# Expert loop of the mixture-of-experts stage: the token gather for a later expert is issued earlier on TensorE, with a separate buffer for the gathered block and matching reordering on ScalarE and VectorE

A Trainium2 kernel in raw Bass, reviewed for correctness before it was run.

## The reference

~~~python
import jax, jax.numpy as jnp
from jax import lax
import numpy as np
D_MODEL = 1024
BATCH = 1
SEQ = 256
DEPTH = 1
CHUNK = 64
Q_BLOCK = 128
RWKV_WIDTH = D_MODEL // 2
RWKV_HEAD = 64
RWKV_HEADS = RWKV_WIDTH // RWKV_HEAD
DECAY_LORA = 64
AAA_LORA = 64
GATE_LORA = 128
DIFF_WIDTH = D_MODEL - RWKV_WIDTH
DIFF_HEAD = 64
DIFF_HEADS = DIFF_WIDTH // (2 * DIFF_HEAD)
MEM_LEN = 256
XATTN_HEADS = 4
XATTN_HEAD = D_MODEL // XATTN_HEADS
N_EXPERTS = 32
TOP_K = 4
D_FF = D_MODEL
SWIGLU_LIMIT = 7.0
SWIGLU_ALPHA = 1.702
MOE_BLOCK = 256
NORM_EPS = 1e-5
GN_EPS = 64e-5
RWKV_COL_SIZES = (RWKV_WIDTH, RWKV_WIDTH, RWKV_WIDTH, DECAY_LORA, AAA_LORA, GATE_LORA)
SHIFT_COLS = sum(RWKV_COL_SIZES)
IN_COLS = SHIFT_COLS + 3 * DIFF_WIDTH
kernel_name = "hybrid_rwkv7_diffattn_moe_block"
def rms_norm(x, g):
    xf = x.astype(jnp.float32)
    y = xf * lax.rsqrt(jnp.mean(xf * xf, axis=-1, keepdims=True) + NORM_EPS)
    return (y * g.astype(jnp.float32)).astype(x.dtype)
def token_shift(p):
    return jnp.pad(p, ((0, 0), (1, 0), (0, 0)))[:, :-1]
def split_cols(p, sizes):
    idx = np.cumsum(sizes)[:-1].tolist()
    return jnp.split(p, idx, axis=-1)
def rwkv7_group(p, mu, w0, w2, a0, a2, g2, k_k, k_a, r_k, lnx_g, lnx_b):
    B, T, _ = p.shape
    H, N = RWKV_HEADS, RWKV_HEAD
    p = p + (token_shift(p) - p) * mu
    r, k, v, wd, ad, gd = split_cols(p, RWKV_COL_SIZES)
    w = -jax.nn.softplus(-(w0 + jnp.tanh(wd) @ w2)) - 0.5
    decay = jnp.exp(-jnp.exp(w.astype(jnp.float32)))
    a = jax.nn.sigmoid(a0 + ad @ a2)
    g = jax.nn.sigmoid(gd) @ g2
    kk = (k * k_k).reshape(B, T, H, N).astype(jnp.float32)
    kk = kk / jnp.maximum(jnp.sqrt(jnp.sum(kk * kk, axis=-1, keepdims=True)), 1e-12)
    k = k * (1.0 + (a - 1.0) * k_a)
    hs = lambda t: jnp.moveaxis(t.reshape(B, T, H, N).astype(jnp.float32), 1, 0)
    rh, kh, vh, ah = hs(r), hs(k), hs(v), hs(a)
    xs = (rh, hs(decay), kh, vh, jnp.moveaxis(kk, 1, 0), ah)
    def step(S, inp):
        rt, wt, kt, vt, kkt, at = inp
        sa = jnp.einsum('bhvk,bhk->bhv', S, -kkt)
        S = S * wt[:, :, None, :] + sa[..., None] * (kkt * at)[:, :, None, :] + vt[..., None] * kt[:, :, None, :]
        return S, jnp.einsum('bhvk,bhk->bhv', S, rt)
    S0 = jnp.zeros((B, H, N, N), jnp.float32)
    _, y = lax.scan(step, S0, xs)
    mean = jnp.mean(y, axis=-1, keepdims=True)
    var = jnp.mean(jnp.square(y - mean), axis=-1, keepdims=True)
    yn = ((y - mean) * lax.rsqrt(var + GN_EPS)).reshape(T, B, H * N)
    yn = yn * lnx_g.astype(jnp.float32) + lnx_b.astype(jnp.float32)
    yn = jnp.moveaxis(yn, 0, 1).reshape(B, T, H, N)
    bonus = jnp.sum(jnp.moveaxis(rh * kh, 0, 1) * r_k.astype(jnp.float32), axis=-1, keepdims=True) * jnp.moveaxis(vh, 0, 1)
    out = (yn + bonus).reshape(B, T, H * N).astype(p.dtype) * g
    return out
def diff_attn_group(q, k, v, lam_q1, lam_k1, lam_q2, lam_k2, subln_g, lambda_init):
    B, T, _ = q.shape
    H, d = DIFF_HEADS, DIFF_HEAD
    NB = T // Q_BLOCK
    qh = jnp.transpose(q.reshape(B, T, H, 2, d), (0, 2, 3, 1, 4))
    kh = jnp.transpose(k.reshape(B, T, H, 2, d), (0, 2, 3, 1, 4))
    vh = jnp.transpose(v.reshape(B, T, H, 2 * d), (0, 2, 1, 3))
    lam = (jnp.exp(jnp.sum(lam_q1.astype(jnp.float32) * lam_k1.astype(jnp.float32)))
           - jnp.exp(jnp.sum(lam_q2.astype(jnp.float32) * lam_k2.astype(jnp.float32))) + lambda_init)
    scale = d ** -0.5
    qb = jnp.moveaxis(qh.reshape(B, H, 2, NB, Q_BLOCK, d), 3, 0)
    k_chunk = jnp.arange(T) // CHUNK
    def block(args):
        qi, bi = args
        s = jnp.einsum('bhcqd,bhckd->bhcqk', qi, kh).astype(jnp.float32) * scale
        q_chunk = (bi * Q_BLOCK + jnp.arange(Q_BLOCK)) // CHUNK
        allowed = k_chunk[None, :] <= q_chunk[:, None]
        s = jnp.where(allowed, s, -1e30)
        pr = jax.nn.softmax(s, axis=-1)
        attn = pr[:, :, 0] - lam * pr[:, :, 1]
        return jnp.einsum('bhqk,bhkd->bhqd', attn.astype(vh.dtype), vh)
    o = lax.map(block, (qb, jnp.arange(NB)))
    o = jnp.moveaxis(o, 0, 2).reshape(B, H, T, 2 * d)
    o = rms_norm(o, subln_g) * (1.0 - lambda_init)
    return jnp.transpose(o, (0, 2, 1, 3)).reshape(B, T, H * 2 * d)
def cross_attn(hn, memn, wq, wkv, wo):
    B, T, _ = hn.shape
    q = (hn @ wq).reshape(B, T, XATTN_HEADS, XATTN_HEAD)
    kv = memn @ wkv
    km, vm = jnp.split(kv, 2, axis=-1)
    km = km.reshape(B, MEM_LEN, XATTN_HEADS, XATTN_HEAD)
    vm = vm.reshape(B, MEM_LEN, XATTN_HEADS, XATTN_HEAD)
    s = jnp.einsum('bqhd,bkhd->bhqk', q, km).astype(jnp.float32) * (XATTN_HEAD ** -0.5)
    pr = jax.nn.softmax(s, axis=-1).astype(vm.dtype)
    o = jnp.einsum('bhqk,bkhd->bqhd', pr, vm).reshape(B, T, D_MODEL)
    return o @ wo
def moe(xn, router_w, router_b, w1, b1, w2, b2):
    B, T, D = xn.shape
    N = B * T
    xf = xn.reshape(N, D)
    logits = (xf @ router_w + router_b).astype(jnp.float32)
    top_v, top_i = lax.top_k(logits, TOP_K)
    gates = jax.nn.softmax(top_v, axis=-1).astype(xn.dtype)
    M = N * TOP_K
    flat_e = top_i.reshape(M).astype(jnp.int32)
    flat_tok = jnp.repeat(jnp.arange(N, dtype=jnp.int32), TOP_K)
    flat_g = gates.reshape(M)
    order = jnp.argsort(flat_e, stable=True)
    sorted_e = flat_e[order]
    counts = jnp.bincount(flat_e, length=N_EXPERTS).astype(jnp.int32)
    offsets = jnp.cumsum(counts) - counts
    padded_counts = ((counts + MOE_BLOCK - 1) // MOE_BLOCK) * MOE_BLOCK
    padded_end = jnp.cumsum(padded_counts)
    padded_off = padded_end - padded_counts
    dest = padded_off[sorted_e] + (jnp.arange(M, dtype=jnp.int32) - offsets[sorted_e])
    P = M + N_EXPERTS * MOE_BLOCK
    NBLK = P // MOE_BLOCK
    row_tok = jnp.full((P,), N, jnp.int32).at[dest].set(flat_tok[order])
    row_g = jnp.zeros((P,), xn.dtype).at[dest].set(flat_g[order])
    block_start = jnp.arange(NBLK, dtype=jnp.int32) * MOE_BLOCK
    block_e = jnp.minimum(jnp.sum(block_start[:, None] >= padded_end[None, :], axis=1), N_EXPERTS - 1)
    x_pad = jnp.concatenate([xf, jnp.zeros((1, D), xf.dtype)], axis=0)
    xin = x_pad[row_tok].reshape(NBLK, MOE_BLOCK, D)
    def expert_block(args):
        xb, e = args
        h = xb @ w1[e] + b1[e]
        gate, lin = jnp.split(h, 2, axis=-1)
        gate = jnp.minimum(gate, SWIGLU_LIMIT)
        lin = jnp.clip(lin, -SWIGLU_LIMIT, SWIGLU_LIMIT)
        act = gate * jax.nn.sigmoid(SWIGLU_ALPHA * gate) * (lin + 1.0)
        return act @ w2[e] + b2[e]
    yb = lax.map(expert_block, (xin, block_e)).reshape(P, D) * row_g[:, None]
    y = jax.ops.segment_sum(yb, row_tok, num_segments=N + 1)[:N]
    return y.reshape(B, T, D)
def setup_inputs(seed: int = 0) -> dict:
    key = jax.random.key(seed)
    ks = iter(jax.random.split(key, 40))
    L, D, E, F = DEPTH, D_MODEL, N_EXPERTS, D_FF
    nrm = lambda shape, s: jax.random.normal(next(ks), shape, jnp.float32) * s
    ratio = jnp.linspace(0.0, 1.0, RWKV_WIDTH, dtype=jnp.float32)
    return {
        "x": nrm((BATCH, SEQ, D), 1.0),
        "mem": nrm((BATCH, MEM_LEN, D), 1.0),
        "norm1_g": 1.0 + nrm((L, D), 0.02),
        "w_in": nrm((L, D, IN_COLS), D ** -0.5),
        "mu_shift": jax.random.uniform(next(ks), (L, SHIFT_COLS), jnp.float32),
        "w0": (-6.5 + 5.0 * ratio ** 0.9)[None, :] + nrm((L, RWKV_WIDTH), 0.1),
        "w2": nrm((L, DECAY_LORA, RWKV_WIDTH), 0.1 * DECAY_LORA ** -0.5),
        "a0": nrm((L, RWKV_WIDTH), 0.1),
        "a2": nrm((L, AAA_LORA, RWKV_WIDTH), AAA_LORA ** -0.5),
        "g2": nrm((L, GATE_LORA, RWKV_WIDTH), GATE_LORA ** -0.5),
        "k_k": 0.85 + nrm((L, RWKV_WIDTH), 0.02),
        "k_a": 1.0 + nrm((L, RWKV_WIDTH), 0.02),
        "r_k": nrm((L, RWKV_HEADS, RWKV_HEAD), 0.1),
        "lnx_g": 1.0 + nrm((L, RWKV_WIDTH), 0.02),
        "lnx_b": nrm((L, RWKV_WIDTH), 0.02),
        "lam_q1": nrm((L, DIFF_HEAD), 0.1),
        "lam_k1": nrm((L, DIFF_HEAD), 0.1),
        "lam_q2": nrm((L, DIFF_HEAD), 0.1),
        "lam_k2": nrm((L, DIFF_HEAD), 0.1),
        "subln_g": 1.0 + nrm((L, 2 * DIFF_HEAD), 0.02),
        "w_out": nrm((L, D, D), D ** -0.5),
        "norm2_g": 1.0 + nrm((L, D), 0.02),
        "mem_norm_g": 1.0 + nrm((L, D), 0.02),
        "wq_x": nrm((L, D, D), D ** -0.5),
        "wkv_x": nrm((L, D, 2 * D), D ** -0.5),
        "wo_x": nrm((L, D, D), D ** -0.5),
        "norm3_g": 1.0 + nrm((L, D), 0.02),
        "router_w": nrm((L, D, E), D ** -0.5),
        "router_b": nrm((L, E), 0.01),
        "moe_w1": nrm((L, E, D, 2 * F), D ** -0.5),
        "moe_b1": nrm((L, E, 2 * F), 0.01),
        "moe_w2": nrm((L, E, F, D), F ** -0.5),
        "moe_b2": nrm((L, E, D), 0.01),
        "final_g": 1.0 + nrm((D,), 0.02),
    }
def reference(x, mem, norm1_g, w_in, mu_shift, w0, w2, a0, a2, g2, k_k, k_a, r_k, lnx_g, lnx_b,
              lam_q1, lam_k1, lam_q2, lam_k2, subln_g, w_out, norm2_g, mem_norm_g, wq_x, wkv_x, wo_x,
              norm3_g, router_w, router_b, moe_w1, moe_b1, moe_w2, moe_b2, final_g):
    h = x
    for i in range(DEPTH):
        lambda_init = 0.8 - 0.6 * float(np.exp(-0.3 * i))
        xn = rms_norm(h, norm1_g[i])
        proj = xn @ w_in[i]
        p_rwkv = proj[..., :SHIFT_COLS]
        q_d, k_d, v_d = split_cols(proj[..., SHIFT_COLS:], (DIFF_WIDTH, DIFF_WIDTH, DIFF_WIDTH))
        y_rwkv = rwkv7_group(p_rwkv, mu_shift[i], w0[i], w2[i], a0[i], a2[i], g2[i],
                             k_k[i], k_a[i], r_k[i], lnx_g[i], lnx_b[i])
        y_diff = diff_attn_group(q_d, k_d, v_d, lam_q1[i], lam_k1[i], lam_q2[i], lam_k2[i],
                                 subln_g[i], lambda_init)
        h = h + jnp.concatenate([y_rwkv, y_diff], axis=-1) @ w_out[i]
        h = h + cross_attn(rms_norm(h, norm2_g[i]), rms_norm(mem, mem_norm_g[i]), wq_x[i], wkv_x[i], wo_x[i])
        h = h + moe(rms_norm(h, norm3_g[i]), router_w[i], router_b[i], moe_w1[i], moe_b1[i], moe_w2[i], moe_b2[i])
    return rms_norm(h, final_g)
_drawn_inputs = setup_inputs
def setup_inputs(seed=0):
    import zlib
    import numpy as np
    out = dict(_drawn_inputs(seed))
    spreads = {}
    factors = {'w2': 4.234,
     'k_k': 4.781,
     'k_a': 2.906,
     'lnx_g': 2.67,
     'norm2_g': 5.141,
     'mem_norm_g': 4.244,
     'moe_b1': 38.543,
     'moe_b2': 44.625,
     'final_g': 8.089,
     'norm3_g': 3.971,
     'router_b': 8.0}
    for name, (base, spread) in spreads.items():
        noise = np.random.default_rng([zlib.crc32(name.encode()), seed]).standard_normal(out[name].shape)
        drawn = base * np.exp(spread * noise) if base else spread * noise
        out[name] = __import__('jax').numpy.asarray(drawn.astype(out[name].dtype))
    for name, factor in factors.items():
        out[name] = (out[name] * factor).astype(out[name].dtype)
    return out
~~~

## The kernel before

This version passed the check below.

Parts that the change does not touch are left out, as marked.

~~~python
import itertools
from contextlib import ExitStack
import concourse.bass as bass
from concourse import mybir
F32 = mybir.dt.float32
BF16 = mybir.dt.bfloat16
I32 = mybir.dt.int32
U32 = mybir.dt.uint32
ALU = mybir.AluOpType
ACT = mybir.ActivationFunctionType
AX = mybir.AxisListType
P = 128
T = 256
NT = T // P
D = 1024
KC = D // P
RW = 512
NH = 8
NP = NH // 2
HD = 64
SHIFT = 3 * RW + 64 + 64 + 128
DH = 4
XH = 4
E = 32
CH = 32
NCH = T // CH
SUB = 16
F = 1024
TOPK = 4
EPS = 1e-5
GN_EPS = 64e-5
LAMBDA_INIT = 0.8 - 0.6
XSCALE = (D // XH) ** -0.5
DSCALE = 64 ** -0.5
NEG_EXP_HALF = -0.6065306597126334
UNSCALED = (2, 3, 6)
SLOT = 2048
RING = 12
PRE = 3
UNIT = 4 * SLOT
SLOTS = 6
SCRATCH = 1024
PER = 3
UNITS_ALL = PER * E
TURN = 2
TURNS = E // TURN
PARTED = (SLOTS, SLOTS + 2)
PAIR = 2 * PER
PAIR_ORDER = ((0, 0), (0, 1), (1, 0), (1, 1), (0, 2), (1, 2))
WCOL = 256
BLK = 64
PASSES = T // BLK
ROWS = [("norm1_g", KC), ("mu_shift", SHIFT // P), ("w0", 4), ("a0", 4), ("k_k", 4), ("k_a", 4), ("r_k", 4),
        ("lnx_g", 4), ("lnx_b", 4), ("norm2_g", KC), ("mem_norm_g", KC), ("norm3_g", KC), ("subln_g", 1)]
ROW = {}
NROWS = 0
# ... lines 57 to 59 left out
PRE_CHUNKS = {}
# ... lines 61 to 65 left out
ORDER = list(PRE_CHUNKS)
FIRST_PIECES = (slice(0, 1), slice(1, 2), slice(2, 4), slice(4, 6), slice(6, 8))
def program(nc, a, out):
    with ExitStack() as ctx:
        def sb(name, shape, dt=F32):
            return ctx.enter_context(nc.sbuf_tensor(name, shape, dt))
        sems = {}
        def sem(name):
            if name not in sems:
                sems[name] = ctx.enter_context(nc.semaphore(name))
            return sems[name]
        ring = sb("ring", [P, RING, SLOT])
        NF = 25088
        arena = sb("arena", [P, NF])
        ps = ctx.enter_context(nc.psum_tensor("ps", [P, 8, 512], F32))
# ... lines 81 to 113 left out
        AR = cut(AR0, NP, NT, 2, P)
        BT, KT = cut(BT0, NP, T), cut(KT0, NP, T)
        Bd, Kd = cut(BK0, NP, T), cut(BK0 + 1024, NP, T)
        xdiag, mdiag = cut(BK0, NT, P), side(6, NT, P)
        fm = side(6, T)
        first = cut(AR0, KC, T + WCOL)
        gT = cut(GT0, NP, T)
        gx = cut(E0, KC, T)
# ... lines 122 to 127 left out
        LGMH = side(4, NT, NH, 4 * CH)
# ... lines 129 to 147 left out
        krs, kra, krb = (cut(KT0 + 256 * n, T) for n in range(3))
        odn = cut(XT0, NT, RW)
        dsq = cut(P0 + 3072, 512)
        osq, ysq = cut(XT0 + 1024, P), side(11, HD)
        squares, squares2 = cut(P0, D), cut(P0 + D, D)
        mem_squares = side(7, D)
        sd = cut(P0 + 3072, NP, HD)
        bv = rT
        qx = cut(E0, KC, T)
        x2T = cut(E0 + 2048, KC, T)
        oT = cut(E0 + 2048, KC, T)
        px = [cut(P0 + 1024 * n, 2, 2, T) for n in range(XH // 2)]
        pxT = [cut(AR0 + 1024 * n, NT, 2, T) for n in range(XH // 2)]
        x3T = cut(P0, KC, T)
        squares4 = cut(P0 + SLOT, WCOL)
        R0 = E0 + 6144
        lgT = cut(P0 + SLOT + WCOL, NT, P)
        lg = cut(R0, NT, E)
        rt = cut(R0 + 64, 64)
        rest = cut(R0 + 128, NT, E)
        ge = cut(R0 + 192, NT, E)
        mask = cut(R0 + 256, NT, E)
        gate = cut(R0 + 320, NT, E)
        queue = cut(R0 + 384, NT, E)
        onehot = cut(R0 + 960, BLK)
        b1a = cut(R0 + 448, 512)
        M0 = P0 + SLOT
        xeT, sg, yy = (cut(M0 + 512 * n, 512) for n in range(3))
        ll, xe, ac, acT = xeT, yy, sg, sg
        gg = ps[:, 4, :]
        post = cut(R0, NT, PASSES + 1, E)
        flat = lambda v: v.rearrange("p a b -> p (a b)")
        gg2, sg2, acT2 = (side(5, 3 * 512)[:, 512 * n:512 * (n + 1)] for n in range(3))
        ac2 = sg2
        units = [flat(ring[:, 4 * u:4 * u + 4, :]) for u in range(3)] + [cut(XT0, UNIT), cut(BT0, UNIT)]
        y = units[2][:, 0:NT * D].rearrange("p (i d) -> p i d", i=NT)
        ident = sb("ident", [P, P])
        extra = sb("extra", [P, SLOT])
        masks = extra[:, 0:512].rearrange("p (a b) -> p a b", a=4)
        onesbd, keep = extra[:, 512:640], extra[:, 640:896]
        hselT = extra[:, 896:896 + P]
        hsel = extra[:, 1408:1440].rearrange("p (a b) -> p a b", a=NP)
        dst_ = extra[:, 1440:1504]
        diagonal = extra[:, 1568:1696].rearrange("p (a b) -> p a b", a=4)
        tail, dec = (extra[:, 1504 + 32 * n:1536 + 32 * n].rearrange("p (a b) -> p a b", a=NP) for n in range(2))
        picks = sb("picks", [P, NT * (BLK + P)])
        sel = picks[:, 0:NT * BLK].rearrange("p (a b) -> p a b", a=NT)
        selg = picks[:, NT * BLK:].rearrange("p (a b) -> p a b", a=NT)
        iota = sb("iota", [P, P])
        tri = sb("tri", [P, P])
        ones = sb("ones", [P, P])
        identE = sb("identE", [P, E + 1])
        prm = sb("prm", [P, NROWS])
        rws = sb("rws", [P, KC, E])
        GT = rws[:, :, :].rearrange("p a b -> p (a b)")
        more = sb("more", [P, SLOT])
        fing = sb("fing", [P, D])
        aside = sb("aside", [P, 3 * WCOL])
        sixth = (extra, cut(AR0, SLOT), more, cut(P0, SLOT))
        def quarter_at(n, k):
            u = n % SLOTS
            return sixth[k][:, :] if u == SLOTS - 1 else units[u][:, k * SLOT:(k + 1) * SLOT]
        def transfers(n):
            if n % SLOTS == SLOTS - 1:
                return 2, 2
            if SLOTS <= n < 2 * SLOTS:
                return 2, 3 if n in PARTED else 2
            if n == 3:
                return 1, 2
            return 1, 1 if 2 * SLOTS <= n < 3 * SLOTS or n >= UNITS_ALL - PAIR else 0
        def landings(n, half):
            return sum(transfers(m)[half] for m in range(n % SLOTS, n + 1, SLOTS))
        rbs = sb("rbs", [P, E])
        mu1 = sb("mu1", [P, SHIFT // P])
        w0h = sb("w0h", [P, 8])
        st = sb("st", [P, 64])
        lam = sb("lam", [P, 8])
        xst = sb("xst", [P, 16])
        wk = sb("wk", [P, 64])
        iota1, lim = wk, mu1
        npass = sb("npass", [1, 1], I32)
        blocks = nc.dram_tensor("blocks", (2, P // SUB, NT * NH, SUB, SUB), F32, kind="Internal").ap()
        filled = [sem(f"bank{b}_filled") for b in range(8)]
        drained = [sem(f"bank{b}_drained") for b in range(8)]
        where, count = {}, [0] * 8
        def place(name, bank):
            assert name not in where
            count[bank] += 1
            where[name] = (bank, count[bank])
        def chunk(label, bank=None):
            place(label, ORDER.index(label) % 2 if bank is None else bank)
        place("x_factors", 2)
        for q in range(2):
# ... lines 241 to 268 left out
        UNITS = [(0, (0, 1, 2, 3)), (1, (0, 1)), (1, (2, 3))]
# ... lines 270 to 364 left out
        def home(n):
            if ORDER[n] == "in2":
                return first[:, :, T:T + WCOL]
            return cut(apart[ORDER[n]], SLOT) if ORDER[n] in apart else ring[:, n % PRE, :]
        landed = [sem(f"slot{s}_landed") for s in range(PRE)]
# ... lines 370 to 379 left out
        def _(sp):
            sp.dma_start(prm[:, :], a["rows"]).then_inc(sem("rows_in"), 16)
            w1v, w2v = a["moe_w1"], a["moe_w2"]
            H = UNIT // 2
            def unit(n, half=None):
# ... lines 385 to 388 left out
                src = w1v[e, t] if t < 2 else w2v[e]
                return src if half is None else src[:, half * H:(half + 1) * H]
            def fill(n, k):
                sp.dma_start(quarter_at(n, k), unit(n)[:, k * SLOT:(k + 1) * SLOT]).then_inc(place_landed[2 * (n % SLOTS) + k // 2], 16)
            def load(n, half=None):
                u = n % SLOTS
                if u == SLOTS - 1:
                    for k in range(4) if half is None else (2 * half, 2 * half + 1):
                        fill(n, k)
                elif half is None:
                    sp.dma_start(units[u], unit(n)).then_inc(place_landed[2 * u], 16)
                else:
# ... lines 401 to 412 left out
            for n, (w, part) in enumerate(PRE_CHUNKS.values()):
                if n > PRE and ORDER[n] not in apart:
                    product(sp, ORDER[n - PRE])
                if ORDER[n] == "wo0":
# ... lines 417 to 424 left out
                if n == 0:
                    for m, ks in enumerate(FIRST_PIECES):
                        sp.dma_start(first[:, ks, :], a["first"][:, ks, :]).then_inc(sem(f"first{m}_in"), 16)
                    continue
                sp.dma_start(home(n), a[w][part]).then_inc(sem(f"{ORDER[n]}_landed") if ORDER[n] in apart else landed[n % PRE], 16)
# ... lines 430 to 445 left out
                if ORDER[n] in ("out3", "wq0"):
# ... lines 447 to 449 left out
                    load(early.pop(0))
            assert not early
            sp.wait_ge(sem("yy_ready"), 1)
            for c in range(2):
                sp.dma_start(yy[c * BLK:c * BLK + E, :], a["moe_b2"][0][:, c * 512:(c + 1) * 512]).then_inc(sem("b2_in"), 16)
            for g in range(4):
                sp.dma_start(b1a[g * E:(g + 1) * E, :], a["moe_b1"][0][:, g * 512:(g + 1) * 512]).then_inc(sem("b1_in"), 16)
# ... lines 457 to 505 left out
            np_ = sp.value_load(npass[0:1, 0:1], min_val=1, max_val=PASSES)
            with sp.If(np_ > 1):
                with sp.Fori(1, np_) as q:
                    sp.wait_ge(sem("yy_filled"), q * E)
                    def released_again(n):
# ... lines 511 to 601 left out
        def _(act):
# ... lines 603 to 790 left out
            for i in range(NT):
                s.activation(aside[:, :], h[:, i, 0:3 * WCOL], ACT.Square, accum_out=st[:, 40 + i:41 + i])\
                 .then_inc(sem("most_squares_ready"), 1)
                act.wait_ge(sem("most_squares_ready"), i + 1)
            copy(x3T[:, 4:6, :], "h2T2", two)
            for i in range(NT):
                copy(x3T[:, 6:8, i * P:(i + 1) * P], f"h2T3_{i}", lambda v: v[:, 0:2 * P].rearrange("p (k t) -> p k t", k=2))
                copy(lgT[:, i, :], f"expert_logits{i}", lambda v: v[:, 0:P])
            for i in range(NT):
                act.wait_ge(sem("top_ready"), i + 1)
                s.activation(ge[:, i, :], lg[:, i, :], ACT.Exp, bias=rt[:, 16 + i:17 + i]).then_inc(sem("gexp_ready"), 1)
            act.wait_ge(sem("sums_opened"), 4)
            for b in range(4):
                s.activation(ps[:, b, :], h[:, b // 2, b % 2 * 512:(b % 2 + 1) * 512], ACT.Copy).then_inc(sem("sums_begun"), 1)
            product(act, "gateT")
            s.activation(GT[:, :], ps[:, where["gateT"][0], 0:T], ACT.Copy).then_inc(sem("GT_ready"), 1)
            act.wait_ge(sem("npass_ready"), 1)
            np_ = act.value_load(npass[0:1, 0:1], min_val=1, max_val=PASSES)
            def sigmoid(it, src, dst):
                act.wait_ge(sem("gate_ready"), it + 1)
                s.activation(dst[:, :], src, ACT.Sigmoid, scale=1.702).then_inc(sem("sig_ready"), 1)
            def take_gates(it, bank=7):
                act.wait_ge(sem("GT_filled"), it + 1)
                s.activation(GT[:, :], ps[:, bank, 0:T], ACT.Copy).then_inc(sem("GT_ready"), 1)
            def take_gathered(it):
                act.wait_ge(sem("xe_filled"), it + 2)
                s.activation(xe[:, :], ps[:, 6, :], ACT.Copy).then_inc(sem("xe_ready"), 1)
            def take_turned(it, dst=acT, bank=7):
                act.wait_ge(sem("acT_filled"), it + 1)
                s.activation(dst[:, :], ps[:, bank, :], ACT.Copy).then_inc(sem("acT_ready"), 1)
            with act.Fori(0, np_) as q:
                with act.Fori(0, E - 1) as e:
                    it = act.snap(q * E + e)
                    sigmoid(it, gg, sg)
                    take_gates(it)
                    take_gathered(it)
                    take_turned(it)
                it = act.snap(q * E + (E - 1))
                sigmoid(it, gg2[:, :], sg2)
                take_turned(it, acT2, 4)
                take_gates(it, 5)
            for n, i in enumerate((1, 0)):
                act.wait_ge(sem(f"sum{i}_ready"), act.snap(np_ * 2))
                s.activation(units[1][:, i * D:(i + 1) * D], ps[:, 2 * i:2 * i + 2, :].rearrange("p a b -> p (a b)"), ACT.Square,
                             accum_out=st[:, 32 + i:33 + i]).then_inc(sem("out_stat_ready"), 1)
            act.wait_ge(sem("out_rstd_ready"), 2)
            act.wait_ge(sem("scaled_by_gain"), 2)
            for c in range(2):
                hv = y[:, 1, c * 512:(c + 1) * 512]
                s.activation(hv, hv, ACT.Copy, scale=st[:, 37:38]).then_inc(sem("y1_ready"), 1)
            for c in range(2):
                act.wait_ge(sem("y1_ready"), c + 1)
                act.dma_start(out[0, P:2 * P, c * 512:(c + 1) * 512], y[:, 1, c * 512:(c + 1) * 512]).then_inc(sem("out1_written"), 16)
        @block.tensor
        def _(pe):
            t = nc.tensor
            def weights(label):
                n = ORDER.index(label)
                if n == 0:
                    return home(n)
                if label in apart:
                    pe.wait_ge(sem(f"{label}_landed"), 16)
                else:
                    pe.wait_ge(landed[n % PRE], 16 * ring_uses(n))
# ... lines 855 to 906 left out
            for k in range(KC):
                for m, ks in enumerate(FIRST_PIECES):
                    if k == ks.start:
                        pe.wait_ge(sem(f"first{m}_in"), 16)
                pe.wait_ge(sem("gx_ready"), k + 1)
                for q in range(2):
# ... lines 913 to 980 left out
            def chunk_products(i):
                o = [begin(pe, f"LGMH{i}{q}") for q in range(2)]
                for j in range(NP):
                    for left, at in ((BT, j * P), (KT, j * P + 2 * CH)):
                        for c, r, tok in in_chunks(i):
                            for q, rows in halves():
                                ins = t.matmul(o[q][r, at:at + 2 * CH], left[rows, j, tok], AR[rows, j, i, :, r],
                                               start=True, stop=True, tile_position=(q * HD, c * CH))
                                if j == NP - 1 and left is KT and c == P // CH - 1:
                                    done(ins, f"LGMH{i}{q}")
            pe.wait_ge(sem("ops_ready"), 1)
# ... lines 992 to 1325 left out
            def gather_turn():
                for m in range(4):
                    ins = t.transpose(ps[:, 6, m * P:(m + 1) * P], xe[:, m * P:(m + 1) * P], ident[:, :])
                ins.then_inc(sem("xeT_filled"), 1)
            def gate_turn(bank=7):
# ... lines 1331 to 1333 left out
            def scatter():
                for i in range(NT):
                    for c in range(2):
                        rows = slice(c * BLK, (c + 1) * BLK)
                        t.matmul(ps[:, 2 * i + c, :], GT[rows, i * P:(i + 1) * P], yy[rows, :], start=False, stop=False,
                                 skip_group_check=True)
            pe.wait_ge(sem("sel_ready"), 2)
# ... lines 1341 to 1348 left out
            def arrived(n, q_, turns=None):
                u = n % SLOTS
                per = 2 if u == SLOTS - 1 else 1
                for half in range(2 if n in PARTED else 1):
                    p = 2 * u + half
                    before = pe.snap(q_ * pass_uses[p] + turns * per) if turns is not None else q_ * pass_uses[p]
                    pe.wait_ge(place_landed[p], before * 16 + landings(n, half) * 16)
                def rest():
                    p = 2 * u + 1
                    if u == SLOTS - 1 and turns is not None:
                        pe.wait_ge(place_landed[p], pe.snap(q_ * pass_uses[p] + turns * 2) * 16 + landings(n, 1) * 16)
                    elif transfers(n)[1] and n not in PARTED:
                        pe.wait_ge(place_landed[p], q_ * (16 * pass_uses[p]) + 16 * landings(n, 1))
                return lambda m: quarter_at(n, m), rest
            def first_layer(w, u, before_rest=lambda: None):
                for k in range(4 * u, 4 * u + 4):
                    if k % 4 == 2:
                        before_rest()
                    for b in range(2):
                        for c in range(2):
                            f0 = b * F + c * 512
                            col = (k % 4) * P + (k // 4) * BLK
                            ins = t.matmul(ps[c * BLK:(c + 1) * BLK, 4 + b, :], xeT[:, col:col + BLK], w(k % 4)[:, f0:f0 + 512],
                                           start=False, stop=(k == KC - 1), skip_group_check=True)
                        if k == 0:
                            ins.then_inc(sem("between_used"), 1)
                    if k in (1, 3):
                        ins.then_inc(eused, 1)
                    if k in (2, 5):
                        ins.then_inc(sem("between_used"), 1)
                    if k in (4, 6):
                        ins.then_inc(sem("slot_used"), 1)
                if u:
                    ins.then_inc(sem("hid_filled"), 1)
            def move_and_gather(it, begun=None):
                pe.wait_ge(sem("GT_ready"), it + 1)
                pe.wait_ge(sem("yy_ready"), it + 1)
                if begun is not None:
                    pe.wait_ge(sem("sums_begun"), 4)
                    pe.wait_ge(sem("yy_begun"), begun)
                scatter()
                pe.wait_ge(sem("selg_ready"), it * 2 + 2)
                gate_turn()
                pe.wait_ge(sem("sel_ready"), it * 2 + 4)
                gather()
            def turn_hidden(it, src=ac, bank=7):
                pe.wait_ge(sem("ac_ready"), it + 1)
                for m in range(4):
                    ins = t.transpose(ps[:, bank, m * P:(m + 1) * P], src[:, m * P:(m + 1) * P], ident[:, :])
                ins.then_inc(sem("acT_filled"), 1)
            def turn_gathered(taken_up):
                pe.wait_ge(sem("xe_ready"), taken_up)
                gather_turn()
            def second_layer(w, src=acT, before_rest=lambda: None):
                for k in range(KC):
                    if k == 4:
                        before_rest()
                    col = (k % 4) * P + (k // 4) * BLK
                    for c in range(2):
                        f0 = k % 2 * D + c * 512
                        ins = t.matmul(ps[c * BLK:(c + 1) * BLK, 7, :], src[:, col:col + BLK], w(k // 2)[:, f0:f0 + 512],
                                       start=(k == 0), stop=(k == KC - 1), skip_group_check=True)
                    if k == 0:
                        ins.then_inc(sem("between_used"), 1)
                    if k in (1, 5):
                        ins.then_inc(sem("slot_used"), 1)
                    if k == 3:
                        ins.then_inc(eused, 1)
                ins.then_inc(sem("yy_filled"), 1)
            def expert(it, weights_of, local, begun=None, block_begun=None):
                if block_begun is None:
                    pe.wait_ge(sem("xeT_ready"), it + 1)
                else:
                    pe.wait_ge(sem("xeT_begun"), block_begun)
                for u in range(2):
                    w, rest = weights_of(u)
                    if u and block_begun is not None:
                        pe.wait_ge(sem("xeT_ready"), it + 1)
                    first_layer(w, u, rest)
                move_and_gather(it, begun)
                pe.wait_ge(sem("GT_ready"), it + 2)
                turn_hidden(it)
                turn_gathered(local)
                bias(it + 1)
                w, rest = weights_of(2)
                pe.wait_ge(sem("acT_ready"), it + 1)
                second_layer(w, acT, rest)
            def last_pair(it, nxt, q_):
                last = UNITS_ALL - PAIR
                pe.wait_ge(sem("xeT_ready"), it + 1)
                w, rest = arrived(last, q_)
                first_layer(w, 0, rest)
                w, rest = arrived(last + 1, q_)
                first_layer(w, 1, rest)
                move_and_gather(it)
                pe.wait_ge(sem("GT_ready"), it + 2)
                turn_hidden(it)
                turn_gathered(pe.snap(q_ * (E - 1) + (E - 1)))
                bias(nxt)
                pe.wait_ge(sem("xeT_ready"), nxt + 1)
                w, rest = arrived(last + 2, q_)
                first_layer(w, 0, rest)
                w, rest = arrived(last + 3, q_)
                first_layer(w, 1, rest)
                pe.wait_ge(sem("acT_ready"), it + 1)
                w, rest = arrived(last + 4, q_)
                second_layer(w, acT, rest)
                pe.wait_ge(sem("gate_ready"), nxt + 1)
                turn_hidden(nxt, ac2, 4)
                pe.wait_ge(sem("yy_ready"), nxt + 1)
                scatter()
                pe.wait_ge(sem("selg_ready"), nxt * 2 + 2)
                pe.wait_ge(sem("lin_read"), nxt + 2)
                gate_turn(5)
                pe.wait_ge(sem("acT_ready"), nxt + 1)
                w, rest = arrived(last + 5, q_)
                second_layer(w, acT2, rest)
                pe.wait_ge(sem("GT_ready"), nxt + 2)
                bias(nxt + 1)
                pe.wait_ge(sem("yy_ready"), nxt + 2)
                for i in (1, 0):
                    for c in range(2):
                        rows = slice(c * BLK, (c + 1) * BLK)
                        t.matmul(ps[:, 2 * i + c, :], GT[rows, i * P:(i + 1) * P], yy[rows, :], start=False, stop=True,
                                 skip_group_check=True).then_inc(sem(f"sum{i}_ready"), 1)
                pe.wait_ge(sem("sel_ready"), nxt * 2 + 4)
                for i in range(NT):
                    gather_turned(i)
            with pe.Fori(0, np_) as q_:
                for j in range(2 * TURN):
                    expert(pe.snap(q_ * E + j), lambda u: arrived(PER * j + u, q_), pe.snap(q_ * (E - 1) + (j + 1)),
                           None if j else pe.snap(q_ * 2 + 2), None if j else pe.snap(q_ + 1))
                with pe.Fori(0, TURNS - 3) as r:
                    first = pe.snap(q_ * E + r * TURN + 2 * TURN)
                    for j in range(TURN):
                        expert(pe.snap(first + j) if j else first, lambda u: arrived(2 * SLOTS + PER * j + u, q_, r),
                               pe.snap(q_ * (E - 1) + r * TURN + (2 * TURN + j + 1)))
                last_pair(pe.snap(q_ * E + (E - 2)), pe.snap(q_ * E + (E - 1)), q_)
        @block.vector
        def _(dve):
            v = nc.vector
            n = [0]
            def link(ins):
                n[0] += 1
                ins.then_inc(sem("dve_step"), 1)
                dve.wait_ge(sem("dve_step"), n[0])
            def dlink(ins, name):
                drain(ins, name)
                taken(dve, name)
            four = lambda x: x.rearrange("p (h k) -> p h k", h=4)
            two = lambda x: x.rearrange("p (a b) -> p a b", a=2)
            def rsqrt(y, x, s1, s2):
                link(v.tensor_scalar(s1, x, -0.5, None, ALU.mult))
                link(v.tensor_scalar(y.bitcast(I32), x.bitcast(I32), -0.5, 1597463007.0, ALU.mult, ALU.add))
                for _ in range(3):
                    link(v.tensor_tensor(s2, y, y, ALU.mult))
                    link(v.tensor_tensor(s2, s2, s1, ALU.mult))
                    link(v.scalar_tensor_tensor(out=y, in0=s2, scalar=1.5, in1=y, op0=ALU.add, op1=ALU.mult))
            def rstd(c0, c1, width, eps):
                x = st[:, c0:c1]
                link(v.tensor_scalar(x, x, 1.0 / width, eps, ALU.mult, ALU.add))
                rsqrt(x, x, wk[:, 0:c1 - c0], wk[:, 32:32 + c1 - c0])
            def spread(nm, c0, diag):
                rstd(c0, c0 + NT, D, EPS)
                for i in range(NT):
# ... lines 1514 to 1516 left out
            for k in range(KC):
                for m, ks in enumerate(FIRST_PIECES):
                    if k == ks.start:
                        dve.wait_ge(sem(f"first{m}_in"), 16)
                r = ROW["norm1_g"] + k
                v.tensor_scalar(gx[:, k, :], first[:, k, 0:T], prm[:, r:r + 1], None, ALU.mult).then_inc(sem("gx_ready"), 1)
            link(v.tensor_scalar(mu1[:, :], prm[:, ROW["mu_shift"]:ROW["mu_shift"] + 14], -1.0, 1.0, ALU.mult, ALU.add))
            dve.sem_inc(sem("mu_ready"), 1)
# ... lines 1525 to 1787 left out
            def residual(w, s, dst, g):
# ... lines 1789 to 1796 left out
                take_half(s, 1, dst, g)
            v.memset(yy[:, :], 0.0).then_inc(sem("yy_ready"), 1)
            link(v.memset(lim[:, 0:1], 3e38))
            link(v.memset(lim[:, 1:2], -3e38))
# ... lines 1801 to 1900 left out
            def take_block_halves():
                dst = xeT[:, :].rearrange("p (m c t) -> p m c t", m=4, c=2)
                src = ps[:, 6, :].rearrange("p (m c t) -> p m c t", m=4, c=2)
                v.tensor_tensor(dst[:, :, 0], src[:, :, 0], gains[:, :, 0], ALU.mult).then_inc(sem("xeT_begun"), 1)
                v.tensor_tensor(dst[:, :, 1], src[:, :, 1], gains[:, :, 1], ALU.mult).then_inc(sem("xeT_ready"), 1)
            def take_block():
                v.tensor_tensor(xeT[:, :].rearrange("p (m c t) -> p m c t", m=4, c=2),
                                ps[:, 6, :].rearrange("p (m c t) -> p m c t", m=4, c=2), gains, ALU.mult).then_inc(sem("xeT_ready"), 1)
            np_ = dve.value_load(npass[0:1, 0:1], min_val=1, max_val=PASSES)
            def gates(it, e, q_):
                dve.wait_ge(sem("post_ready"), q_ + 1)
                dve.wait_ge(sem("GT_ready"), it + 1)
                for i in range(NT):
                    v.tensor_scalar(selg[:, i, :], iota[:, :], postv[i][:, bass.ds(it, 1)], gate[:, i, bass.ds(e, 1)],
                                    ALU.is_equal, ALU.mult).then_inc(sem("selg_ready"), 1)
            def choice(it):
                dve.wait_ge(sem("xe_filled"), it + 1)
                for i in range(NT):
                    v.tensor_scalar(sel[:, i, :], iota[:, 0:BLK], postv[i][:, bass.ds(it + 1, 1)], st[:, 6 + i:7 + i], ALU.is_equal, ALU.mult)\
                        .then_inc(sem("sel_ready"), 1)
            def swiglu(it, e, gg, sg, ac):
                dve.wait_ge(sem("hid_filled"), it + 1)
                v.tensor_scalar(gg, ps[:, 4, :], 7.0, None, ALU.min).then_inc(sem("gate_ready"), 1)
                v.tensor_scalar(ll[:, :], ps[:, 5, :], 7.0, -7.0, ALU.min, ALU.max).then_inc(sem("lin_read"), 1)
                v.tensor_copy(onehot[:, :], identE[:, bass.ds(e + 1, 1)].to_broadcast([P, BLK])).then_inc(sem("onehot_ready"), 1)
                dve.wait_ge(sem("lin_read"), it + 2)
                dve.wait_ge(sem("gate_ready"), it + 1)
                dve.wait_ge(sem("sig_ready"), it + 1)
                v.scalar_tensor_tensor(out=ll[:, :], in0=ll[:, :], scalar=1.0, in1=gg, op0=ALU.add, op1=ALU.mult)\
                    .then_inc(sem("swi_step"), 1)
                dve.wait_ge(sem("swi_step"), it + 1)
                v.tensor_tensor(ac[:, :], ll[:, :], sg[:, :], ALU.mult).then_inc(sem("ac_ready"), 1)
            def take_second(it):
                dve.wait_ge(sem("yy_filled"), it + 1)
                v.tensor_copy(yy[:, :], ps[:, 7, :]).then_inc(sem("yy_ready"), 1)
            with dve.Fori(0, np_) as q_:
                dve.wait_ge(sem("xe_filled"), dve.snap(q_ * E + 1))
                take_block_halves()
                dve.wait_ge(sem("b2_in"), 32)
                v.tensor_scalar(yy[:, :], yy[:, :], lim[:, 0:1], lim[:, 1:2], ALU.min, ALU.max).then_inc(sem("yy_begun"), 1)
                dve.wait_ge(sem("yy_begun"), q_ * 2 + 1)
                v.memset(lim[:, 0:2], 0.0).then_inc(sem("yy_begun"), 1)
                dve.wait_ge(sem("yy_begun"), q_ * 2 + 2)
                for k in range(PASSES + 1):
                    ins = v.tensor_scalar(post[:, :, k, :], queue[:, :, :], -1.0 - BLK * k, None, ALU.add)
                ins.then_inc(sem("post_ready"), 1)
                with dve.Fori(0, E - 2) as e:
                    it = dve.snap(q_ * E + e)
                    gates(it, e, q_)
                    choice(it)
                    swiglu(it, e, gg, sg, ac)
                    dve.wait_ge(sem("xeT_filled"), dve.snap(q_ * (E - 1) + e + 1))
                    take_block()
                    take_second(it)
                it, nxt = dve.snap(q_ * E + (E - 2)), dve.snap(q_ * E + (E - 1))
                gates(it, E - 2, q_)
                choice(it)
                swiglu(it, E - 2, gg, sg, ac)
                dve.wait_ge(sem("xeT_filled"), dve.snap(q_ * (E - 1) + (E - 1)))
                take_block()
                gates(nxt, E - 1, q_)
                choice(nxt)
                swiglu(nxt, E - 1, gg2[:, :], sg2, ac2)
                take_second(it)
                take_second(nxt)
            dve.wait_ge(sem("fing_in"), 16)
            for c in range(2):
                cols = slice(c * 512, (c + 1) * 512)
                dve.wait_ge(sem("out_stat_ready"), 1)
                v.tensor_tensor(y[:, 1, cols], ps[:, 2 + c, :], fing[:, cols], ALU.mult).then_inc(sem("scaled_by_gain"), 1)
            dve.wait_ge(sem("out_stat_ready"), 2)
            x, r, s2 = st[:, 34:36], st[:, 36:38], st[:, 38:40]
            link(v.tensor_scalar(x, st[:, 32:34], -0.5 / D, -0.5 * EPS, ALU.mult, ALU.add))
            link(v.tensor_scalar(r.bitcast(I32), x.bitcast(I32), -0.5, 519526879.0, ALU.mult, ALU.add))
            for _ in range(3):
                link(v.tensor_tensor(s2, r, r, ALU.mult))
                link(v.tensor_tensor(s2, s2, x, ALU.mult))
                link(v.scalar_tensor_tensor(out=r, in0=s2, scalar=1.5, in1=r, op0=ALU.add, op1=ALU.mult))
            dve.sem_inc(sem("out_rstd_ready"), 2)
            for c in range(2):
                cols = slice(c * 512, (c + 1) * 512)
                v.scalar_tensor_tensor(out=y[:, 0, cols], in0=ps[:, c, :], scalar=st[:, 36:37], in1=fing[:, cols], op0=ALU.mult,
                                       op1=ALU.mult).then_inc(sem("y0_ready"), 1)
_INS = ["x", "mem", "norm1_g", "w_in", "mu_shift", "w0", "w2", "a0", "a2", "g2", "k_k", "k_a", "r_k", "lnx_g", "lnx_b",
        "lam_q1", "lam_k1", "lam_q2", "lam_k2", "subln_g", "w_out", "norm2_g", "mem_norm_g", "wq_x", "wkv_x", "wo_x",
        "norm3_g", "router_w", "router_b", "moe_w1", "moe_b1", "moe_w2", "moe_b2", "final_g"]
def kernel(**inputs):
    import numpy as _np
    import concourse.bacc as _bacc
    from concourse import mybir as _mybir
    from concourse.bass_utils import run_bass_kernel_spmd as _run
    nc = _bacc.Bacc("TRN2", target_bir_lowering=False, num_devices=1, dynamic_dma_scratch_size=SCRATCH)
    arrays, aps = {}, {}
# ... lines 1994 to 2000 left out
    extra = {
        "first": _np.concatenate([_np.asarray(inputs["x"])[0].reshape(T, KC, P).transpose(2, 1, 0),
                                  in_chunks(_np.asarray(inputs["w_in"]))[PRE_CHUNKS["in2"][1]].reshape(P, KC, WCOL)], axis=2),
        "mem_turned": _np.asarray(inputs["mem"])[0].reshape(T, KC, P).transpose(2, 1, 0).reshape(P, KC * T),
# ... lines 2005 to 2009 left out
    for name in [n for n in _INS if n not in extra and n not in ROW and not n.startswith("lam_")] + list(extra):
# ... lines 2011 to 2013 left out
        aps[name] = nc.dram_tensor(f"in_{name}", v.shape, _mybir.dt.from_np(v.dtype), kind="ExternalInput").ap()
    out = nc.dram_tensor("out_0", (1, T, D), F32, kind="ExternalOutput").ap()
# ... lines 2016 to 2019 left out
~~~

## The change

The change takes the gather of the next expert's tokens out of the middle of an expert and issues it at the end of the expert before, so that its PSUM evacuation overlaps the first-layer matmuls. To allow this, `xe` gets its own space in `aside` instead of sharing `yy`, `move_and_gather` is split into `move` and `gather_next`, and ScalarE takes the gathered block first in each trip. VectorE builds the selection matrix one expert further ahead: once before its loop, then after each `take_block`. The first expert of a pass still gathers inside its own body to prime the pipeline.

~~~diff
--- before.py
+++ after.py
@@ -172,9 +172,9 @@
         onehot = cut(R0 + 960, BLK)
         b1a = cut(R0 + 448, 512)
         M0 = P0 + SLOT
         xeT, sg, yy = (cut(M0 + 512 * n, 512) for n in range(3))
-        ll, xe, ac, acT = xeT, yy, sg, sg
+        ll, ac, acT = xeT, sg, sg
         gg = ps[:, 4, :]
         post = cut(R0, NT, PASSES + 1, E)
         flat = lambda v: v.rearrange("p a b -> p (a b)")
         gg2, sg2, acT2 = (side(5, 3 * 512)[:, 512 * n:512 * (n + 1)] for n in range(3))
@@ -202,8 +202,9 @@
         GT = rws[:, :, :].rearrange("p a b -> p (a b)")
         more = sb("more", [P, SLOT])
         fing = sb("fing", [P, D])
         aside = sb("aside", [P, 3 * WCOL])
+        xe = aside[:, 0:512]
         sixth = (extra, cut(AR0, SLOT), more, cut(P0, SLOT))
         def quarter_at(n, k):
             u = n % SLOTS
             return sixth[k][:, :] if u == SLOTS - 1 else units[u][:, k * SLOT:(k + 1) * SLOT]
@@ -818,13 +819,18 @@
             def take_turned(it, dst=acT, bank=7):
                 act.wait_ge(sem("acT_filled"), it + 1)
                 s.activation(dst[:, :], ps[:, bank, :], ACT.Copy).then_inc(sem("acT_ready"), 1)
             with act.Fori(0, np_) as q:
-                with act.Fori(0, E - 1) as e:
+                it = act.snap(q * E)
+                sigmoid(it, gg, sg)
+                take_gates(it)
+                take_gathered(it)
+                take_turned(it)
+                with act.Fori(1, E - 1) as e:
                     it = act.snap(q * E + e)
+                    take_gathered(it)
                     sigmoid(it, gg, sg)
                     take_gates(it)
-                    take_gathered(it)
                     take_turned(it)
                 it = act.snap(q * E + (E - 1))
                 sigmoid(it, gg2[:, :], sg2)
                 take_turned(it, acT2, 4)
@@ -1379,17 +1385,18 @@
                     if k in (4, 6):
                         ins.then_inc(sem("slot_used"), 1)
                 if u:
                     ins.then_inc(sem("hid_filled"), 1)
-            def move_and_gather(it, begun=None):
+            def move(it, begun=None):
                 pe.wait_ge(sem("GT_ready"), it + 1)
                 pe.wait_ge(sem("yy_ready"), it + 1)
                 if begun is not None:
                     pe.wait_ge(sem("sums_begun"), 4)
                     pe.wait_ge(sem("yy_begun"), begun)
                 scatter()
                 pe.wait_ge(sem("selg_ready"), it * 2 + 2)
                 gate_turn()
+            def gather_next(it):
                 pe.wait_ge(sem("sel_ready"), it * 2 + 4)
                 gather()
             def turn_hidden(it, src=ac, bank=7):
                 pe.wait_ge(sem("ac_ready"), it + 1)
@@ -1414,9 +1421,9 @@
                         ins.then_inc(sem("slot_used"), 1)
                     if k == 3:
                         ins.then_inc(eused, 1)
                 ins.then_inc(sem("yy_filled"), 1)
-            def expert(it, weights_of, local, begun=None, block_begun=None):
+            def expert(it, weights_of, local, nxt, begun=None, block_begun=None):
                 if block_begun is None:
                     pe.wait_ge(sem("xeT_ready"), it + 1)
                 else:
                     pe.wait_ge(sem("xeT_begun"), block_begun)
@@ -1424,27 +1431,31 @@
                     w, rest = weights_of(u)
                     if u and block_begun is not None:
                         pe.wait_ge(sem("xeT_ready"), it + 1)
                     first_layer(w, u, rest)
-                move_and_gather(it, begun)
+                move(it, begun)
+                if block_begun is not None:
+                    gather_next(it)
+                turn_gathered(local)
                 pe.wait_ge(sem("GT_ready"), it + 2)
                 turn_hidden(it)
-                turn_gathered(local)
                 bias(it + 1)
                 w, rest = weights_of(2)
                 pe.wait_ge(sem("acT_ready"), it + 1)
                 second_layer(w, acT, rest)
+                pe.wait_ge(sem("xeT_ready"), it + 2)
+                gather_next(nxt)
             def last_pair(it, nxt, q_):
                 last = UNITS_ALL - PAIR
                 pe.wait_ge(sem("xeT_ready"), it + 1)
                 w, rest = arrived(last, q_)
                 first_layer(w, 0, rest)
                 w, rest = arrived(last + 1, q_)
                 first_layer(w, 1, rest)
-                move_and_gather(it)
+                move(it)
+                turn_gathered(pe.snap(q_ * (E - 1) + (E - 1)))
                 pe.wait_ge(sem("GT_ready"), it + 2)
                 turn_hidden(it)
-                turn_gathered(pe.snap(q_ * (E - 1) + (E - 1)))
                 bias(nxt)
                 pe.wait_ge(sem("xeT_ready"), nxt + 1)
                 w, rest = arrived(last + 2, q_)
                 first_layer(w, 0, rest)
@@ -1476,14 +1487,14 @@
                     gather_turned(i)
             with pe.Fori(0, np_) as q_:
                 for j in range(2 * TURN):
                     expert(pe.snap(q_ * E + j), lambda u: arrived(PER * j + u, q_), pe.snap(q_ * (E - 1) + (j + 1)),
-                           None if j else pe.snap(q_ * 2 + 2), None if j else pe.snap(q_ + 1))
+                           pe.snap(q_ * E + (j + 1)), None if j else pe.snap(q_ * 2 + 2), None if j else pe.snap(q_ + 1))
                 with pe.Fori(0, TURNS - 3) as r:
                     first = pe.snap(q_ * E + r * TURN + 2 * TURN)
                     for j in range(TURN):
                         expert(pe.snap(first + j) if j else first, lambda u: arrived(2 * SLOTS + PER * j + u, q_, r),
-                               pe.snap(q_ * (E - 1) + r * TURN + (2 * TURN + j + 1)))
+                               pe.snap(q_ * (E - 1) + r * TURN + (2 * TURN + j + 1)), pe.snap(first + (j + 1)))
                 last_pair(pe.snap(q_ * E + (E - 2)), pe.snap(q_ * E + (E - 1)), q_)
         @block.vector
         def _(dve):
             v = nc.vector
@@ -1943,19 +1954,19 @@
                 dve.wait_ge(sem("yy_begun"), q_ * 2 + 2)
                 for k in range(PASSES + 1):
                     ins = v.tensor_scalar(post[:, :, k, :], queue[:, :, :], -1.0 - BLK * k, None, ALU.add)
                 ins.then_inc(sem("post_ready"), 1)
+                choice(dve.snap(q_ * E))
                 with dve.Fori(0, E - 2) as e:
                     it = dve.snap(q_ * E + e)
                     gates(it, e, q_)
-                    choice(it)
                     swiglu(it, e, gg, sg, ac)
                     dve.wait_ge(sem("xeT_filled"), dve.snap(q_ * (E - 1) + e + 1))
                     take_block()
+                    choice(dve.snap(it + 1))
                     take_second(it)
                 it, nxt = dve.snap(q_ * E + (E - 2)), dve.snap(q_ * E + (E - 1))
                 gates(it, E - 2, q_)
-                choice(it)
                 swiglu(it, E - 2, gg, sg, ac)
                 dve.wait_ge(sem("xeT_filled"), dve.snap(q_ * (E - 1) + (E - 1)))
                 take_block()
                 gates(nxt, E - 1, q_)
~~~

## The check

The check is the build for the chip, then a run in the instruction-level simulator with its race detector on. The run must end, and the outputs must be finite and agree with the reference within bounds. The ways it can end:

A. it passes
B. a data race: two accesses to the same memory (SBUF, PSUM or DRAM) that nothing orders, a PSUM bank conflict among them
C. a semaphore race: a wait that different increments can meet, or an increment or clear that is not ordered with a wait and can change what the wait sees
D. deadlock or hang: instructions wait on each other for ever, whether the build finds the cycle, the simulator stops, or the run times out
E. NaN or inf turns up in an output or on the way
F. wrong values: finite, but they differ from the reference by more than the check allows
G. a read of memory that was never written or still holds another tile's data, or an access out of bounds
H. the build refuses the kernel: no space, an operand or instruction that the hardware rules do not allow, or a check of the builder such as low-precision accumulation
I. the chip stops the program with an error

## The review, before the run

**Counts.** TensorE gathers in expert 0 (`if block_begun is not None: gather_next(it)`) and at the end of experts 0 to 29. That is 31 gathers, and with the one turned gather `xe_filled` rises by 32 per pass. ScalarE calls `take_gathered` for 0 and for 1 to 30, so `xe_ready` rises by 31, matching `local` up to `q_ * (E - 1) + 31`. VectorE calls `choice` once before the loop, 30 times inside it and once in the tail. That makes 32 calls and 64 `sel_ready` increments. At the end of expert `it`, `gather_next(nxt)` needs `2*it + 6`; the prologue's 2 plus 2·(it+2) gives exactly that.

**Deadlock.**
- In expert 0, `choice(0)` needs `xe_filled >= 1`, already met.
- `gather_next(0)` needs `sel_ready >= 4`, which `choice(0)` supplies. `take_gathered(0)` needs 2, which that gather supplies.
- In trip `it`, `choice(it + 1)` needs `xe_filled >= it + 2`. That gather ran at the end of expert `it - 1`, or, for the first expert of a pass, inside its own body.
- The end-of-expert wait `xeT_ready >= it + 2` comes from `take_block`, which precedes `take_second`. No cycle was found.

**Bank 6.** Gather, ScalarE copy, transposes and VectorE read follow one another through `xe_filled`, `xe_ready`, `xeT_filled` and `xeT_ready`. The next gather waits for `xeT_ready >= it + 2`. Safe.

**Bank 7 and banks 4/5.** `gate_turn` still follows `yy_ready`. `turn_hidden` still follows `GT_ready >= it + 2`. `bias(it + 1)` still follows the `ac_ready` wait. Safe.

**`xe` in `aside`.** The visible earlier writes are ScalarE squares, each waited on through `most_squares_ready`. A new `xe` is written only after a gather that follows the old transposes on TensorE. Safe as far as the shown lines go. `yy` is not overwritten while awaiting `scatter`.

**`sel`.** Each `choice` waits for the gather that read the old contents. Safe.

**`post`: the place that deserves the least trust.** VectorE writes `post` with five `tensor_scalar` instructions, and only the last signals: `ins.then_inc(sem("post_ready"), 1)`. The next line is now `choice(dve.snap(q_ * E))`, which reads `postv[i][:, bass.ds(it + 1, 1)]` as a pointer scalar.

For q = 0 this is column 1, written by the k = 0 instruction a few lines earlier. The only wait in `choice` is `xe_filled >= q*E + 1`, already satisfied at the top of the pass and unrelated to these writes. The wait that orders them, `dve.wait_ge(sem("post_ready"), q_ + 1)`, is inside `gates`, which now runs after this `choice`. Before the change `gates` always came first.

Program order on VectorE is not enough. The Trainium skill's VectorE page says the drain between operations does not make a same-engine read-after-write safe, and names a per-partition scalar operand as a stale case. The kernel follows that rule throughout: `link` waits on its own increment, and `post_ready` is waited on by VectorE itself. The four intervening instructions might hide the problem on silicon, but a detector that follows semaphores sees write and read unordered.

**A second loosened edge.** `ll` aliases `xeT`. `turn_gathered` used to follow `turn_hidden`, so `xeT_filled` implied `ac_ready`. Now `take_block` can overwrite `xeT` with only program order behind the `ac` instruction that reads `ll`. This is a same-engine write after read, weaker than the `post` case, but unguarded too.

**Build and numerics.** Shapes are unchanged, `aside` has 768 columns for 512 used, and arithmetic is the same. Extra `snap` values add little register pressure.

Chances: A 0.11, B 0.82, C 0.01, D 0.02, E 0.005, F 0.015, G 0.01, H 0.01, I 0.00.
Forecast: B

## The result

The version failed with a data race.

~~~text
RaceCondition: Single-core race (core 0)
READ(arena) without proper synchronization with prior op WRITE(arena) which is DVE instruction #398, but this READ is only synchronized with DVE instructions through #397.
Prior Instruction I-5308 : DVE TensorScalarPtr wait:S[yy_begun]>=R[DVE_tmp_5305] out=[dt.float32@arena_set+10240:[[25088, 128], [160, 2], [1, 32]]] in=[dt.float32@arena_set+10624:[[25088, 128], [1, 64]], -1] op0=AluOpType.add reverse0=False op1=AluOpType.bypass reverse1=False apply_transpose=False is_tensor_scalar_addr=False is_scalar_tensor_tensor=False is_tensor_tensor_scan=False negate_second_output=False 
Current Instruction I-5314 : DVE TensorScalarPtr out=[dt.float32@picks_set:[[384, 128], [1, 64]]] in=[dt.float32@iota_set:[[128, 128], [1, 64]], dt.float32@arena_set:R[DVE_tmp_5319][[25088, 128], [1, 1]], dt.float32@st_set+6:[[64, 128], [1, 1]]] op0=AluOpType.is_equal reverse0=False op1=AluOpType.mult reverse1=False apply_transpose=False is_tensor_scalar_addr=False is_scalar_tensor_tensor=False is_tensor_tensor_scan=False negate_second_output=False  update:S[sel_ready]++1
~~~

## The repair

A later version passed the same check. Against the failing version:

~~~diff
--- before.py
+++ after.py
@@ -1949,30 +1949,33 @@
                 take_block_halves()
                 dve.wait_ge(sem("b2_in"), 32)
                 v.tensor_scalar(yy[:, :], yy[:, :], lim[:, 0:1], lim[:, 1:2], ALU.min, ALU.max).then_inc(sem("yy_begun"), 1)
                 dve.wait_ge(sem("yy_begun"), q_ * 2 + 1)
                 v.memset(lim[:, 0:2], 0.0).then_inc(sem("yy_begun"), 1)
                 dve.wait_ge(sem("yy_begun"), q_ * 2 + 2)
                 for k in range(PASSES + 1):
                     ins = v.tensor_scalar(post[:, :, k, :], queue[:, :, :], -1.0 - BLK * k, None, ALU.add)
                 ins.then_inc(sem("post_ready"), 1)
+                dve.wait_ge(sem("post_ready"), q_ + 1)
                 choice(dve.snap(q_ * E))
                 with dve.Fori(0, E - 2) as e:
                     it = dve.snap(q_ * E + e)
                     gates(it, e, q_)
                     swiglu(it, e, gg, sg, ac)
+                    dve.wait_ge(sem("ac_ready"), dve.snap(it + 1))
                     dve.wait_ge(sem("xeT_filled"), dve.snap(q_ * (E - 1) + e + 1))
                     take_block()
                     choice(dve.snap(it + 1))
                     take_second(it)
                 it, nxt = dve.snap(q_ * E + (E - 2)), dve.snap(q_ * E + (E - 1))
                 gates(it, E - 2, q_)
                 swiglu(it, E - 2, gg, sg, ac)
+                dve.wait_ge(sem("ac_ready"), dve.snap(it + 1))
                 dve.wait_ge(sem("xeT_filled"), dve.snap(q_ * (E - 1) + (E - 1)))
                 take_block()
                 gates(nxt, E - 1, q_)
                 choice(nxt)
                 swiglu(nxt, E - 1, gg2[:, :], sg2, ac2)
                 take_second(it)
                 take_second(nxt)
             dve.wait_ge(sem("fing_in"), 16)
             for c in range(2):
~~~

## Which parts matter

Each of these was run through the same check:

- only the part of the repair at lines 1958 to 1958 (from `choice(dve.snap(q_ * E))`) of the failing version: failed with a data race ("RaceCondition: Single-core race (core 0) / WRITE(arena) without proper synchronization with prior op READ(arena) which is DVE instruction #411, but this WRITE is only synchronized with DVE instructions through #410. / Prior Instruction I-5385 : DVE TensorTensor wait:S[swi_step]>=R[DVE_tmp_5339] out=[dt.float32@arena_set+13824:[[25088, 128], [1, 512]]] in=[dt.float32@arena_set+13312:[[25088, 128], [1, 512]], dt.float32@arena_set+13824:[[25088, 128], [1, 512]]] op=AluOpType.mult  update:S[ac_ready]++1")
- only the part of the repair at lines 1963 to 1963 (from `dve.wait_ge(sem("xeT_filled"), dve.snap(q_ * (E - 1) + e + 1))`) of the failing version: failed with a data race, as before
- only the part of the repair at lines 1970 to 1970 (from `dve.wait_ge(sem("xeT_filled"), dve.snap(q_ * (E - 1) + (E - 1)))`) of the failing version: failed with a data race, as before
- the repair without its part at lines 1958 to 1958 (from `choice(dve.snap(q_ * E))`) of the failing version: failed with a data race, as before
- the repair without its part at lines 1963 to 1963 (from `dve.wait_ge(sem("xeT_filled"), dve.snap(q_ * (E - 1) + e + 1))`) of the failing version: failed with a data race ("RaceCondition: Single-core race (core 0) / WRITE(arena) without proper synchronization with prior op READ(arena) which is DVE instruction #411, but this WRITE is only synchronized with DVE instructions through #410. / Prior Instruction I-5385 : DVE TensorTensor wait:S[swi_step]>=R[DVE_tmp_5339] out=[dt.float32@arena_set+13824:[[25088, 128], [1, 512]]] in=[dt.float32@arena_set+13312:[[25088, 128], [1, 512]], dt.float32@arena_set+13824:[[25088, 128], [1, 512]]] op=AluOpType.mult  update:S[ac_ready]++1")
- the repair without its part at lines 1970 to 1970 (from `dve.wait_ge(sem("xeT_filled"), dve.snap(q_ * (E - 1) + (E - 1)))`) of the failing version: failed with a data race ("RaceCondition: Single-core race (core 0) / WRITE(arena) without proper synchronization with prior op READ(arena) which is DVE instruction #741, but this WRITE is only synchronized with DVE instructions through #740. / Prior Instruction I-5443 : DVE TensorTensor wait:S[swi_step]>=R[DVE_tmp_5415] out=[dt.float32@arena_set+13824:[[25088, 128], [1, 512]]] in=[dt.float32@arena_set+13312:[[25088, 128], [1, 512]], dt.float32@arena_set+13824:[[25088, 128], [1, 512]]] op=AluOpType.mult  update:S[ac_ready]++1")

## Why

There are two kinds of unordered pair on VectorE, the second of them in two places. The first produced the printed message.

**The `post` read.** VectorE fills `post` with `ins = v.tensor_scalar(post[:, :, k, :], queue[:, :, :], -1.0 - BLK * k, None, ALU.add)` for k = 0 to 4. Only the last of the five signals, by `ins.then_inc(sem("post_ready"), 1)`. The next line, `choice(dve.snap(q_ * E))`, uses `postv[i][:, bass.ds(it + 1, 1)]` as a per-partition scalar.

Between the two, `choice` waits only for `xe_filled >= it + 1`. The top of the pass has already waited for that value, and the gather behind it does not follow the `post` writes. The wait that does order them, `dve.wait_ge(sem("post_ready"), q_ + 1)`, sits in `gates`. Before the change `gates` ran ahead of the first `choice`; afterwards it runs behind it.

The message fits line by line:
- The prior write goes to `arena_set+10240` with row step 160, which is 5 · 32, and its immediate is -1. It reads `arena_set+10624`, 384 further on, where `queue = cut(R0 + 384, NT, E)` lies. So it is the k = 0 instruction, #398.
- The current read writes the first 64 columns of `picks`, which is `sel[:, 0, :]`, so it is i = 0 of `choice`.
- The last VectorE wait on VectorE's own work is the `yy_begun` wait behind `v.memset(lim[:, 0:2], 0.0)`. That memset directly precedes the k = 0 instruction, hence "only synchronized ... through #397".

**The `ll` read.** `ll` is `xeT`. In `swiglu`, the `ac` product reads `ll`; `take_block` then writes `xeT` after waiting only for `xeT_filled`. On TensorE, `turn_gathered(local)` used to follow `turn_hidden(it)`, which waits for `ac_ready`, so `xeT_filled` implied that the product was done. The change puts `turn_gathered` first in both `expert` and `last_pair`, and that edge is gone.

The instruction numbers confirm it. After #398 come k = 1 to 4 (#399–402), `choice` (#403–404), `gates` (#405–406) and the five instructions of `swiglu` (#407–411). So #411 is the `ac` product of trip e = 0, with inputs at 13312 (`ll`) and 13824 (`sg`). A trip has 2 + 5 + 1 + 2 + 1 = 11 VectorE instructions. Thirty trips add 330, so #741 is the `ac` product of the tail expert E − 2.

**The repair.** All three added waits are needed:
- `dve.wait_ge(sem("post_ready"), q_ + 1)` removes the first race. Alone, it exposes the race at #411; without it the original message stays.
- The `ac_ready` wait in the loop removes the race at #411. Without it the run fails there.
- The `ac_ready` wait in the tail removes the race at #741. Without it the run fails there.

Each is a cure, since it adds the missing order with a semaphore the producer already increments. `post_ready` rises once per pass. `ac_ready` rises once per expert, so `it + 1` names exactly the product in question. The TensorE and ScalarE reordering, the new place of `xe` and the moved `choice` calls stay as they were and pass with these waits.

The two `ac_ready` messages are printed without the current instruction. That it is `take_block` follows from the code and from where the repair works. Whether restoring the old TensorE order would also remove those two races is not run.

## On a chip

The Trainium skill's VectorE page says program order and the drain do not make a same-engine read-after-write safe, a `[P,1]` scalar operand included, but also that one intervening VectorE instruction removed the stale read it measured. In the first pass four instructions stand between the k = 0 write and `choice`, so harm there is doubtful. For the overwrite of `ll`, nothing shown measures harm on a chip.

## The review in hindsight

The forecast was right, and the deciding step was asking which wait orders the new `choice` after the `post` writes. The review found that `xe_filled` is "already satisfied at the top of the pass and unrelated to these writes" and that the real wait sits in `gates`, "which now runs after this `choice`". It even predicted the k = 0 write that the message names.

It also found the second fault, that with `turn_gathered` moved ahead `xeT_filled` no longer implies `ac_ready`. Loose, as far as this check goes, is the ranking "weaker than the `post` case, but unguarded too". The check treats that pair as a full race: with only the `post` wait added, the run still fails. The review also did not say that the edge breaks in two places. The loop and the tail each have their own `take_block`, and `last_pair` was reordered just as `expert` was.

## What to carry to other kernels

When a call moves ahead of another on one engine, list the waits inside the call it passes; a wait written there may have been guarding the moved call as well. When an engine's steps are swapped, ask which completions its semaphore used to imply for other engines, above all where two names share storage, as `ll` and `xeT` do. In these runs the race detector did not accept VectorE's program order between two of its own instructions, for an overwrite after a read too, so look for the chain of semaphores that orders each such pair, in the loop and again in any peeled tail.
